# A change to a kernel

A Trainium2 kernel in Tile for eight cores. Each change is traced through the code before it is run; then its result is given, and at the end why.

## The inputs

From the reference program:

~~~python
D_MODEL = 1024
BATCH = 1
SEQ = 2048
DEPTH = 2
CHUNK = 64
PLE_DIM = 256
N_A = DEPTH // 2
N_B = DEPTH - N_A
POOL_WINDOWS = (2, 4, 8, 16)
N_POOL_GROUPS = len(POOL_WINDOWS)
POOL_GROUP_DIM = D_MODEL // N_POOL_GROUPS
POOL_WMAX = max(POOL_WINDOWS)
SB_HEADS = 16
SB_HEAD_DIM = D_MODEL // SB_HEADS
SB_SCALE = SB_HEAD_DIM ** -0.5
Q_BLOCK = 128
EPS = 1e-6
kernel_name = "yoco_pool_stickbreaking_hybrid"
_drawn_inputs = setup_float32
def setup_float32(seed: int = 0) -> dict:
    key = jax.random.key(0)
    ks = jax.random.split(key, 20)
    D, C = D_MODEL, POOL_GROUP_DIM
    f32 = jnp.float32
    def nrm(k, shape, fan_in, gain=1.0):
        return jax.random.normal(k, shape, f32) * (gain * fan_in ** -0.5)
    def gain(k, shape):
        return 1.0 + 0.05 * jax.random.normal(k, shape, f32)
    return {
        "x": jax.random.normal(ks[0], (BATCH, SEQ, D), f32),
        "p": jax.random.normal(ks[1], (DEPTH, BATCH, SEQ, PLE_DIM), f32),
        "a_norm": gain(ks[2], (N_A, D)),
        "a_w_in": nrm(ks[3], (N_A, D, 2 * D), D),
        "a_w_group": nrm(ks[4], (N_A, N_POOL_GROUPS, C, C), C),
        "a_scale": gain(ks[5], (N_A, D)),
        "a_w_out": nrm(ks[6], (N_A, D, D), D, 0.5),
        "kv_norm": gain(ks[7], (D,)),
        "w_kv": nrm(ks[8], (D, 2 * D), D),
        "k_norm": gain(ks[9], (SB_HEAD_DIM,)),
        "b_norm": gain(ks[10], (N_B, D)),
        "b_w_in": nrm(ks[11], (N_B, D, 2 * D), D),
        "b_q_norm": gain(ks[12], (N_B, SB_HEAD_DIM)),
        "b_w_out": nrm(ks[13], (N_B, D, D), D, 0.5),
        "ple_w": nrm(ks[14], (DEPTH, PLE_DIM, D), PLE_DIM, 0.5),
        "ple_gate_w": nrm(ks[15], (DEPTH, D, D), D),
    }
def setup_float32(seed=0):
    import zlib
    import numpy as np
    out = dict(_drawn_inputs(seed))
    spreads = {}
    factors = {'a_norm': 3.169,
     'a_scale': 4.426,
     'kv_norm': 6.002,
     'k_norm': 8.0,
     'b_norm': 5.954,
     'b_q_norm': 8.0}
    for name, (base, spread) in spreads.items():
        noise = np.random.default_rng([zlib.crc32(name.encode()), seed]).standard_normal(out[name].shape)
        drawn = base * np.exp(spread * noise) if base else spread * noise
        out[name] = __import__('jax').numpy.asarray(drawn.astype(out[name].dtype))
    for name, factor in factors.items():
        out[name] = (out[name] * factor).astype(out[name].dtype)
    return out
def setup_inputs():
    return {k: jnp.asarray(v).astype(jnp.bfloat16) for k, v in setup_float32(0).items()}
~~~

## The kernel

This version passes the check below.

~~~python
import numpy as np
import ml_dtypes
import concourse.bass as bass
import concourse.tile as tile
from concourse import mybir
from contextlib import ExitStack
F32 = mybir.dt.float32
BF16 = mybir.dt.bfloat16
F16 = mybir.dt.float16
I32 = mybir.dt.int32
ACT = mybir.ActivationFunctionType
ALU = mybir.AluOpType
AX = mybir.AxisListType
PSUM = bass.MemoryType.PSUM
D = 1024
KT = 8
EPS = 1e-6
NC = 8
GROUPS = [list(range(8))]
WINDOWS = (2, 4, 8, 16)
def input_shard_spec() -> dict[str, tuple]:
    return {}
SEG = 64
ORD = (0, 4, 1, 5, 2, 6, 3, 7)
def _band_tables():
    t = np.arange(128)[None, :]
    s = np.arange(128)[:, None]
    k = np.arange(16)[:, None]
    th = np.arange(16)[None, :]
    def one(first, segs):
        size = 128 // segs
        main = np.zeros((128, 4, 128), np.float32)
        halo = np.zeros((32, 4, segs, 16), np.float32)
        out = np.zeros((128, 640), np.float32)
        for g, w in enumerate(WINDOWS):
            cnt = np.minimum(t + 1, w) if first else np.full_like(t, w)
            main[:, g] = np.where((s <= t) & (s > t - w) & (s // size == t // size), 1.0 / cnt, 0.0) - (s == t)
            if not first:
                for x in range(segs):
                    lo = 16 * (x + 2 - segs)
                    halo[lo:lo + 16, g, x] = np.where(k - 16 > th - w, 1.0 / w, 0.0)
        out[:, 0:512] = main.reshape(128, 512)
        out[:32, 512:512 + 64 * segs] = halo.reshape(32, 64 * segs)
        return out
    return np.concatenate([one(c == 0, 1) for c in range(NC)] + [one(False, 2)], axis=0)
def _const_table():
    ident = np.eye(128, dtype=np.float32)
    flip = ident[::-1].copy()
    swap = np.roll(ident, SEG, axis=0)
    flip64 = flip @ swap
    p = np.arange(128)[:, None]
    c = np.arange(128)[None, :]
    mask = np.where(c <= p, -1e30, 0.0)
    step = np.where(p == c + 1, 1.0, 0.0) - ident
    ones = np.where(p == 0, 1.0, 0.0) + 0.0 * c
    edge = np.where((p == 0) & (c == 127), 1.0, 0.0)
    bf = np.concatenate([mask, swap @ mask, ident], axis=1).astype(ml_dtypes.bfloat16).view(np.uint16)
    hf = np.concatenate([ident, flip, flip64, swap, step, ones, edge, swap @ step, swap @ ones, swap @ edge],
                        axis=1).astype(np.float16).view(np.uint16)
    return np.concatenate([bf, hf], axis=1).view(ml_dtypes.bfloat16)
def kernel(tc: tile.TileContext, ins: dict, outs: list) -> None:
    nc = tc.nc
    out = outs[0]
    bands_d = nc.inline_tensor(_band_tables().astype(np.float16), name="bands")
    const_d = nc.inline_tensor(_const_table(), name="consts")
    pid = nc.sync.partition_id()
    outer, stage_a = ExitStack(), ExitStack()
    def pool(es, name, bufs, **kw):
        return es.enter_context(tc.tile_pool(name=name, bufs=bufs, **kw))
    cp = pool(outer, "const", 1)
    kp = pool(outer, "keep", 1)
    sp = pool(outer, "small", 2)
    b1p = pool(outer, "b1", 2)
    bk = pool(outer, "b1keep", 1)
    psB = pool(outer, "psB", 2, space=PSUM)
    wa = pool(stage_a, "wA", 1)
    aa = pool(stage_a, "actA", 1)
    psA = pool(stage_a, "psA", 3, space=PSUM)
    consts = cp.tile([128, 13 * 128], BF16, name="consts_sb")
    nc.scalar.dma_start(out=consts[:, 256:512], in_=const_d[:, 256:512])
    ident = consts[:, 256:384]
    masks = [consts[:, 128 * n:128 * n + 128] for n in range(2)]
    (ident16, flip16, flip64, swap16, step16, ones16, edge16, step16s, ones16s, edge16s) = [
        consts[:, 128 * n:128 * n + 128].bitcast(F16) for n in range(3, 13)]
    band_sb = [cp.tile([128, 640], F16, name=f"band{h}") for h in range(2)]
    grow = cp.tile([32, 128], BF16, name="grow")
    hrow = cp.tile([2, 128], BF16, name="hrow")
    for n, src in enumerate([ins["a_norm"][0, :], ins["a_scale"][0, :], ins["b_norm"][0, :], ins["kv_norm"][:]]):
        nc.scalar.dma_start(out=grow[8 * n:8 * n + 8, :], in_=src.rearrange("(kt p) -> kt p", p=128))
    x_sb = [aa.tile([128, D], BF16, name=f"x{h}") for h in range(2)]
    xh_sb = [aa.tile([128, D], BF16, name=f"xo{h}", tag=f"sg{h}") for h in range(2)]
    warm = cp.tile([128, 1], F32, name="warm")
    nc.vector.memset(warm[:], 0.0)
    nc.scalar.activation(warm[:], warm[:], ACT.Sigmoid)
    for h in range(2):
        for q in range(1, 4):
            nc.gpsimd.memset(xh_sb[h][32 * q:32 * q + 32, :], 0.0)
    def rows(dst, src, h):
        if h == 0:
            nc.sync.dma_start(out=dst[:, :], in_=src[bass.ds(pid * 128, 128), :])
        else:
            for x in range(2):
                nc.sync.dma_start(out=dst[64 * x:64 * x + 64, :], in_=src[bass.ds(pid * 64 + 1024 + 512 * x, 64), :])
    def load_x(h):
        rows(x_sb[h], ins["x"][0], h)
        if h == 0:
            prev = (pid + 15) % 16
            nc.sync.dma_start(out=xh_sb[h][0:32, :], in_=ins["x"][0, bass.ds(prev * 128 + 96, 32), :])
        else:
            for x in range(2):
                nc.sync.dma_start(out=xh_sb[h][16 * x:16 * x + 16, :],
                                  in_=ins["x"][0, bass.ds(pid * 64 + 1008 + 512 * x, 16), :])
    def load_w(p_, src, cols, name, splits=1, after=None):
        w = p_.tile([128, src.shape[0] // 128, cols], BF16, tag=name, name=name)
        v = src.rearrange("(kt p) n -> p kt n", p=128)
        step = cols // splits
        for s in range(splits):
            ld = nc.sync.dma_start(out=w[:, :, s * step:(s + 1) * step], in_=v[:, :, s * step:(s + 1) * step])
            if after is not None:
                tc.add_manual_dep(ld.ins, after.ins.name,
                                  mybir.DependencyInfo(mybir.DependencyClass.Sync, mybir.DependencyReason.DATA),
                                  reason="load behind the exchange")
        return w
    load_x(0)
    nc.sync.dma_start(out=band_sb[0][:], in_=bands_d[bass.ds(pid * 128, 128), :])
    w_in = wa.tile([128, KT, 2048], BF16, name="w_in")
    w_in_v = ins["a_w_in"][0].rearrange("(kt p) n -> p kt n", p=128)
    for s in range(4):
        nc.sync.dma_start(out=w_in[:, :, s * 512:(s + 1) * 512], in_=w_in_v[:, :, s * 512:(s + 1) * 512])
        if s == 0:
            load_x(1)
            nc.sync.dma_start(out=band_sb[1][:], in_=bands_d[1024:1152, :])
    w_grp = wa.tile([128, 4, 2, 256], BF16, name="w_grp")
    nc.sync.dma_start(out=w_grp[:], in_=ins["a_w_group"][0].rearrange("g (ct p) d -> p g ct d", p=128))
    w_out = load_w(wa, ins["a_w_out"][0], D, "w_out", 2)
    nc.sync.dma_start(out=consts[:, 512:], in_=const_d[:, 512:])
    nc.sync.dma_start(out=consts[:, 0:256], in_=const_d[:, 0:256])
    p_sb = []
    for h in range(2):
        pt = aa.tile([128, 256], BF16, name=f"p0{h}")
        rows(pt, ins["p"][0, 0], h)
        p_sb.append(pt)
    for n, src in enumerate([ins["k_norm"].rearrange("(o h p) -> o h p", o=1, h=1),
                             ins["b_q_norm"].rearrange("o (h p) -> o h p", h=1)]):
        nc.sync.dma_start(out=hrow[n:n + 1, :].rearrange("o (h p) -> o h p", h=2), in_=src.to_broadcast([1, 2, 64]))
    ple0 = load_w(wa, ins["ple_w"][0], D, "ple0")
    gate0 = load_w(wa, ins["ple_gate_w"][0], D, "gate0", 2)
    w4r = bk.tile([128, KT, 512], BF16, name="w4r", tag="kv")
    w4 = kp.tile([128, KT, 512], F16, name="w4")
    for n, (src, off) in enumerate([
        (ins["b_w_in"][0], 0), (ins["w_kv"], 0), (ins["w_kv"], 1024), (ins["b_w_in"][0], 1024),
    ]):
        v = src.rearrange("(kt p) n -> p kt n", p=128)
        nc.sync.dma_start(out=w4r[:, :, n * 128:(n + 1) * 128], in_=v[:, :, bass.ds(pid * 128 + off, 128)])
    ple1 = load_w(kp, ins["ple_w"][1], D, "ple1")
    p1_sb = []
    for h in range(2):
        pt = kp.tile([128, 256], BF16, name=f"p1{h}")
        rows(pt, ins["p"][1, 0], h)
        p1_sb.append(pt)
    zeros = cp.tile([128, 1], F32, name="zeros")
    nc.gpsimd.memset(zeros[:], 0.0)
    gps0 = psA.tile([128, 1024], BF16, tag="d0", name="gT")
    nc.tensor.transpose(gps0[:, 0:32], grow[:], ident[0:32, 0:32])
    gains = cp.tile([128, 32], F32, name="gains")
    nc.vector.tensor_copy(gains[:], gps0[:, 0:32])
    a_norm, a_scale = gains[:, 0:8], gains[:, 8:16]
    def rsqrt(ss, n, inv, tag):
        v = sp.tile([128, n], F32, name="rs_v", tag=f"{tag}v")
        nc.vector.tensor_scalar(v[:], ss, inv, EPS, op0=ALU.mult, op1=ALU.add)
        y = sp.tile([128, n], I32, name="rs_y", tag=f"{tag}y")
        nc.vector.tensor_scalar(y[:], v[:].bitcast(I32), -0.5, float(0x5F3759DF), op0=ALU.mult, op1=ALU.add)
        yf = y[:].bitcast(F32)
        t = sp.tile([128, n], F32, name="rs_t", tag=f"{tag}t")
        for _ in range(2):
            nc.vector.scalar_tensor_tensor(t[:], yf, -0.5, v[:], op0=ALU.mult, op1=ALU.mult)
            nc.vector.tensor_tensor(t[:], t[:], yf, op=ALU.mult)
            nc.vector.scalar_tensor_tensor(yf, t[:], 1.5, yf, op0=ALU.add, op1=ALU.mult)
        return yf
    def transposes(src, perm, dst_ps, n=KT):
        for kt in range(n):
            nc.tensor.transpose(dst_ps[:, kt * 128:(kt + 1) * 128], src[:, kt * 128:(kt + 1) * 128], perm)
    class Stream:
        def __init__(self, act, ps, sfx):
            self.act, self.ps, self.sfx = act, ps, sfx
            self.n = 0
        def sb(self, shape, dtype, tag, name=None):
            self.n += 1
            return self.act.tile(shape, dtype, tag=f"{tag}{self.sfx}", name=f"{name or tag}{self.sfx}_{self.n}")
        def d(self, dtype=F32):
            self.n += 1
            return self.ps.tile([128, 512 if dtype == F32 else 1024], dtype, tag=f"d{self.sfx}",
                                name=f"d{self.sfx}_{self.n}")
    def gate_stage(S, xa, pt, ple, gate, res, ev=None, add=None):
        xab = S.sb([128, D], BF16, "xab")
        nc.scalar.copy(xab[:], xa[:])
        tps = S.d(BF16)
        transposes(xab, ident, tps)
        xaT = S.sb([128, KT, 128], BF16, "pooT")
        if ev is None:
            nc.vector.tensor_copy(xaT[:].rearrange("p a b -> p (a b)"), tps[:])
        else:
            nc.scalar.copy(xaT[:].rearrange("p a b -> p (a b)"), tps[:])
        pps = S.d(BF16)
        transposes(pt, ident, pps, 2)
        pT = S.sb([128, 2, 128], BF16, "pT")
        nc.scalar.copy(pT[:].rearrange("p a b -> p (a b)"), pps[:, 0:256])
        for n in range(2):
            sl = slice(n * 512, (n + 1) * 512)
            gps = S.d()
            for kt in range(KT):
                nc.tensor.matmul(gps[:], lhsT=xaT[:, kt, :], rhs=gate[:, kt, sl], start=kt == 0, stop=kt == KT - 1)
            sg = S.sb([128, 512], F32, "sg")
            nc.scalar.activation(sg[:], gps[:], ACT.Sigmoid)
            lps = S.d()
            for kt in range(2):
                nc.tensor.matmul(lps[:], lhsT=pT[:, kt, :], rhs=ple[:, kt, sl], start=kt == 0, stop=kt == 1)
            nc.vector.tensor_tensor(sg[:], lps[:], sg[:], op=ALU.mult)
            (add or nc.vector).tensor_tensor(res[:, sl], xa[:, sl], sg[:], op=ALU.add)
    def phase_a(h, S):
        stat = cp.tile([128, 2], F32, name=f"statA{h}")
        nc.vector.memset(stat[:], 1.0)
        junk = S.sb([128, D], BF16, "xab")
        junk2 = S.sb([128, D], BF16, "hn")
        nc.vector.tensor_tensor_reduce(junk[:], x_sb[h][:], x_sb[h][:], 1.0, 0.0, ALU.mult, ALU.add, stat[:, 0:1])
        nc.scalar.activation(junk2[0:32, :], xh_sb[h][0:32, :], ACT.Square, accum_out=stat[0:32, 1:2])
        rA = rsqrt(stat[:], 2, 1.0 / D, f"rA{h}")
        segs = 1 + h
        hw = 640 + 64 * segs
        bs = S.sb([128, 768], F16, "xs")
        nc.vector.tensor_scalar(bs[:, 0:512], band_sb[h][:, 0:512], rA[:, 0:1], None, op0=ALU.mult)
        nc.vector.tensor_scalar(bs[:, 640:hw], band_sb[h][:, 512:hw - 128], rA[:, 1:2], None, op0=ALU.mult)
        nc.vector.tensor_scalar(bs[:, 512:640], ident16, rA[:, 0:1], None, op0=ALU.mult)
        hpT = S.sb([128, KT, 512], F16, "hpT")
        for kt in range(KT):
            ps = S.d()
            nc.tensor.matmul(ps[:], lhsT=x_sb[h][:, kt * 128:(kt + 1) * 128], rhs=bs[:, 0:512],
                             start=True, stop=False, skip_group_check=True)
            nc.tensor.matmul(ps[:].rearrange("p (g t) -> p g t", g=4 * segs)[:, :, 0:16],
                             lhsT=xh_sb[h][:, kt * 128:(kt + 1) * 128],
                             rhs=bs[:, 640:hw].rearrange("p (g t) -> p g t", g=4 * segs),
                             start=False, stop=True, skip_group_check=True)
            if kt % 2:
                nc.scalar.activation(hpT[:, kt, :], ps[:], ACT.Copy, scale=a_norm[:, kt:kt + 1])
            else:
                nc.vector.tensor_scalar(hpT[:, kt, :], ps[:], a_norm[:, kt:kt + 1], None, op0=ALU.mult)
        hT = S.sb([128, KT, 128], F16, "hT")
        for q in range(2):
            tps = S.d()
            for kt in range(4 * q, 4 * q + 4):
                nc.tensor.matmul(tps[:, (kt % 4) * 128:(kt % 4) * 128 + 128], lhsT=x_sb[h][:, kt * 128:(kt + 1) * 128],
                                 rhs=bs[:, 512:640], start=True, stop=True)
            nc.vector.tensor_tensor(hT[:, 4 * q:4 * q + 4, :], tps[:].rearrange("p (a b) -> p a b", a=4),
                                    a_norm[:, 4 * q:4 * q + 4].unsqueeze(2).to_broadcast([128, 4, 128]), op=ALU.mult)
        pooT = S.sb([128, KT, 128], F16, "pooT")
        for half in range(2):
            ps = S.d()
            for c in range(4):
                ct = half * 4 + c
                for kt in range(KT):
                    nc.tensor.matmul(ps[:, c * 128:(c + 1) * 128], lhsT=w_in[:, kt, ct * 128:(ct + 1) * 128],
                                     rhs=hpT[:, kt, (ct // 2) * 128:(ct // 2 + 1) * 128],
                                     start=kt == 0, stop=kt == KT - 1)
            nc.scalar.copy(pooT[:, half * 4:half * 4 + 4, :].rearrange("p a b -> p (a b)"), ps[:])
        zs = S.sb([128, KT, 128], F16, "zs")
        for half in range(2):
            ps = S.d()
            for c in range(4):
                ct = half * 4 + c
                for kt in range(KT):
                    nc.tensor.matmul(ps[:, c * 128:(c + 1) * 128],
                                     lhsT=w_in[:, kt, 1024 + ct * 128:1024 + (ct + 1) * 128],
                                     rhs=hT[:, kt, :], start=kt == 0, stop=kt == KT - 1)
            zsl = zs[:, half * 4:half * 4 + 4, :]
            nc.scalar.activation(zsl.rearrange("p a b -> p (a b)"), ps[:], ACT.Sigmoid)
            for c in range(4):
                ct = half * 4 + c
                nc.vector.scalar_tensor_tensor(zs[:, ct, :], ps[:, c * 128:(c + 1) * 128],
                                               a_scale[:, ct:ct + 1], zs[:, ct, :], op0=ALU.mult, op1=ALU.mult)
        yT = S.sb([128, KT, 128], F16, "hT")
        for half in range(2):
            ps = S.d()
            for c in range(4):
                dt_ = half * 4 + c
                g, dd = dt_ // 2, dt_ % 2
                for ct in range(2):
                    nc.tensor.matmul(ps[:, c * 128:(c + 1) * 128], lhsT=w_grp[:, g, ct, dd * 128:(dd + 1) * 128],
                                     rhs=pooT[:, 2 * g + ct, :], start=ct == 0, stop=ct == 1)
            nc.vector.tensor_tensor(yT[:, half * 4:half * 4 + 4, :].rearrange("p a b -> p (a b)"), ps[:],
                                    zs[:, half * 4:half * 4 + 4, :].rearrange("p a b -> p (a b)"), op=ALU.mult)
        xa = S.sb([128, D], F32, "xa")
        for n in range(2):
            ps = S.d()
            for kt in range(KT):
                nc.tensor.matmul(ps[:], lhsT=yT[:, kt, :], rhs=w_out[:, kt, n * 512:(n + 1) * 512],
                                 start=kt == 0, stop=kt == KT - 1)
            nc.vector.tensor_tensor(xa[:, n * 512:(n + 1) * 512], ps[:], x_sb[h][:, n * 512:(n + 1) * 512], op=ALU.add)
        x1 = kp.tile([128, D], F32, name=f"x1{h}")
        gate_stage(S, xa, p_sb[h], ple0, gate0, x1)
        return x1
    def phase_a_tail(h, S, x1):
        st = sp.tile([128, 1], F32, name=f"st{h}", tag=f"st{h}")
        junk = S.sb([128, D], BF16, "xab")
        nc.scalar.activation(junk[:], x1[:], ACT.Square, accum_out=st[:])
        r1 = rsqrt(st[:], 1, 1.0 / D, f"r1{h}")
        xn = S.sb([128, D], F16, "hn")
        nc.vector.tensor_scalar(xn[:], x1[:], r1[:, 0:1], None, op0=ALU.mult)
        tps = S.d(F16)
        transposes(xn, flip16, tps)
        xs = kp.tile([128, D], F16, name=f"xs{h}")
        nc.scalar.copy(xs[:], tps[:])
        return xs
    def exchange(dst, src, pattern, kind):
        with tc.collective(replica_groups=GROUPS, shared_outs=[dst], sems=1) as cc:
            (recv,) = cc.sems
            inc = cc.remote_dma_broadcast_einops(dst, src, remote_sem=recv, **{kind: pattern})
            cc.wait_inc(recv, inc, acquire=[dst], expected_ns=6500)
    for n in range(4):
        for kt in range(KT):
            gi = 16 if n in (0, 3) else 24
            nc.gpsimd.tensor_scalar(w4[:, kt, n * 128:(n + 1) * 128], w4r[:, kt, n * 128:(n + 1) * 128],
                                    gains[:, gi + kt:gi + kt + 1], 1.0, op0=ALU.mult, op1=ALU.mult)
    kvz = bk.tile([128, 3, 16, 128], F16, name="kv", tag="kv")
    kT, vv, zz = kvz[:, 0], kvz[:, 1], kvz[:, 2]
    qp = bk.tile([128, 16, 2, 128], F16, name="qp")
    qkn = [bk.tile([128, 2, 3, 128], F16, name=f"qkn{n}") for n in range(2)]
    for n in range(2):
        nc.gpsimd.memset(qkn[n][:], 0.0)
    xall = [kp.tile([128, 8, D], F16, name="xall0", tag="xall0"), None]
    x1s = [None, None]
    def rsqrt_ops(eng, ss, n, inv, tag):
        v = sp.tile([128, n], F32, name="rs_v", tag=f"{tag}v")
        y = sp.tile([128, n], I32, name="rs_y", tag=f"{tag}y")
        t = sp.tile([128, n], F32, name="rs_t", tag=f"{tag}t")
        yf = y[:].bitcast(F32)
        ops = [
            lambda: eng.tensor_scalar(v[:], ss, inv, EPS, op0=ALU.mult, op1=ALU.add),
            lambda: eng.tensor_scalar(y[:], v[:].bitcast(I32), -0.5, float(0x5F3759DF), op0=ALU.mult, op1=ALU.add),
        ]
        if eng is nc.gpsimd:
            ops.append(lambda: eng.tensor_scalar(v[:], v[:], -0.5, None, op0=ALU.mult))
        for _ in range(2):
            if eng is nc.gpsimd:
                ops += [
                    lambda: eng.tensor_tensor(t[:], yf, yf, op=ALU.mult),
                    lambda: eng.tensor_tensor(t[:], t[:], v[:], op=ALU.mult),
                    lambda: eng.tensor_scalar(t[:], t[:], 1.5, None, op0=ALU.add),
                    lambda: eng.tensor_tensor(yf, t[:], yf, op=ALU.mult),
                ]
            else:
                ops += [
                    lambda: eng.scalar_tensor_tensor(t[:], yf, -0.5, v[:], op0=ALU.mult, op1=ALU.mult),
                    lambda: eng.tensor_tensor(t[:], t[:], yf, op=ALU.mult),
                    lambda: eng.scalar_tensor_tensor(yf, t[:], 1.5, yf, op0=ALU.add, op1=ALU.mult),
                ]
        return ops, yf
    class B1:
        def __init__(self, g):
            self.g = g
            self.raw = b1p.tile([128, 2, 256], F32, name=f"raw{g}", tag="raw")
            self.sq = b1p.tile([128, 2, 256], F32, name=f"sq{g}", tag="sq", bufs=1)
            self.ps, self.sgz = [None, None], [None, None]
        def mm(self, a, part):
            i = 2 * self.g + a
            if part == 0:
                self.ps[a] = psB.tile([128, 512], F32, tag="d", name=f"b{self.g}{a}")
            for kt in range(4 * part, 4 * part + 4):
                if i < 8:
                    lhsT = xall[0][:, i, kt * 128:(kt + 1) * 128]
                else:
                    lhsT = self.rows[a][:, kt * 128:(kt + 1) * 128]
                self.last = nc.tensor.matmul(self.ps[a][:], lhsT=lhsT,
                                             rhs=w4[:, kt, :], start=kt == 0, stop=kt == KT - 1)
        def pack(self, a):
            i = 2 * self.g + a
            r, c = 2 * (i % 4), 64 if i < 12 else 0
            self.rows = getattr(self, "rows", {})
            self.rows[a] = pa.tile([128, D], F16, name=f"rows{i}", tag="rows", bufs=2)
            nc.gpsimd.tensor_copy(self.rows[a][:].rearrange("p (k r c) -> p k r c", k=KT, r=2),
                                  xall[1][:, r:r + 2, :].rearrange("p r (k c) -> p k r c", k=KT)[:, :, :, c:c + 64])
        def evac(self, a, eng):
            ps, slot = self.ps[a], 15 - 2 * self.g - a
            nc.scalar.copy(self.raw[:, a, :], ps[:, 0:256])
            if eng is nc.vector:
                nc.scalar.activation(self.sq[:, a, :], ps[:, 0:256], ACT.Square)
            nc.scalar.copy(kvz[:, 1:3, slot, :], ps[:, 256:512].rearrange("p (b c) -> p b c", b=2))
            self.sgz[a] = b1p.tile([128, 128], F32, name=f"sgz{self.g}{a}", tag="sgz")
            nc.scalar.activation(self.sgz[a][:], ps[:, 384:512], ACT.Sigmoid)
        def spread(self, a, eng):
            slot, raw = 15 - 2 * self.g - a, self.raw[:, a, :]
            if eng is not nc.vector:
                eng.tensor_tensor(self.sq[:, a, :], raw, raw, op=ALU.mult)
            (nc.gpsimd if self.g > 2 else eng).tensor_tensor(zz[:, slot, :], zz[:, slot, :], self.sgz[a][:], op=ALU.mult)
        def chain(self, eng):
            ssum = sp.tile([128, 8], F32, name=f"ssum{self.g}", tag="ssum")
            ops, rr = rsqrt_ops(eng, ssum[:], 8, 1.0 / 64, "rq")
            self.rr = rr.rearrange("p (a g) -> p a g", a=2)
            return [lambda: nc.vector.tensor_reduce(ssum[:], self.sq[:].rearrange("p a (g d) -> p (a g) d", d=64),
                                                    axis=AX.X, op=ALU.add)] + ops
        def norm(self, eng):
            qk = qkn[self.g % 2]
            for a in range(2):
                flat = qk[:, a].rearrange("p b c -> p (b c)")
                eng.tensor_tensor(
                    flat.rearrange("p (g d) -> p g d", d=64)[:, 0:4:3, :],
                    self.raw[:, a, 0:128].rearrange("p (g d) -> p g d", d=64),
                    self.rr[:, a, 0:2].unsqueeze(2).to_broadcast([128, 2, 64]), op=ALU.mult)
                eng.tensor_tensor(
                    qk[:, a, 2, :].rearrange("p (g d) -> p g d", d=64),
                    self.raw[:, a, 128:256].rearrange("p (g d) -> p g d", d=64),
                    self.rr[:, a, 2:4].unsqueeze(2).to_broadcast([128, 2, 64]), op=ALU.mult)
        def transpose(self):
            self.tps = psB.tile([128, 1024], F16, tag="d", name=f"bt{self.g}")
            for a in range(2):
                for w in range(3):
                    nc.tensor.transpose(self.tps[:, (a * 4 + w) * 128:(a * 4 + w + 1) * 128],
                                        qkn[self.g % 2][:, a, w, :], swap16 if w == 2 and self.g > 3 else ident16)
        def diff(self):
            self.dps = psT.tile([128, 512], F32, tag="t", name=f"dv{self.g}")
            for a in range(2):
                slot, o = 15 - 2 * self.g - a, self.dps[:, (1 - a) * 128:(2 - a) * 128]
                nc.tensor.matmul(o, lhsT=step16 if slot > 7 else step16s, rhs=vv[:, slot, :], start=a == 0, stop=slot == 15,
                                 skip_group_check=True)
                if slot < 15:
                    nc.tensor.matmul(o, lhsT=edge16 if slot > 6 else edge16s, rhs=vv[:, slot + 1, :], start=False, stop=True,
                                     skip_group_check=True)
        def keep_diff(self):
            lo = 14 - 2 * self.g
            nc.scalar.copy(dv[:, lo:lo + 2, :].rearrange("p a b -> p (a b)"), self.dps[:, 0:256])
        def place(self):
            t4 = self.tps[:].rearrange("p (a w t) -> p a w t", a=2, w=4)
            for a in range(2):
                slot = 15 - 2 * self.g - a
                nc.scalar.copy(qp[:, slot], t4[:, a, 0:2, :])
                self.placed = nc.scalar.activation(kT[:, slot, :], t4[:, a, 2, :], ACT.Copy, scale=gqk[:])
        def project_now(self):
            for a in range(2):
                self.mm(a, 0)
                self.mm(a, 1)
                self.evac(a, nc.vector)
                self.spread(a, nc.vector)
            for op in self.chain(nc.vector):
                op()
            self.norm(nc.vector)
    S0, S1 = Stream(aa, psA, "0"), Stream(aa, psA, "1")
    x1s[0] = phase_a(0, S0)
    xs0 = phase_a_tail(0, S0, x1s[0])
    hps = psB.tile([128, 1024], BF16, tag="d", name="hT_")
    nc.tensor.transpose(hps[:, 0:2], hrow[:], ident[0:2, 0:2])
    hg = cp.tile([128, 2], F32, name="hg")
    nc.vector.tensor_copy(hg[:], hps[:, 0:2])
    gqk = cp.tile([128, 1], F32, name="gqk")
    nc.vector.tensor_tensor(gqk[:], hg[:, 0:1], hg[:, 1:2], op=ALU.mult)
    exchange(xall[0][:], xs0[:], "R p f -> S p R f", "repeat")
    x1s[1] = phase_a(1, S1)
    b1s = [B1(0)]
    b1s[0].project_now()
    with tc.issue_after(b1s[0].last.ins):
        xs1 = phase_a_tail(1, S1, x1s[1])
    stage_a.close()
    rt = dict(reuse_waits="tile")
    bp = pool(outer, "B", 1, **rt)
    pP = pool(outer, "attP", 5, **rt)
    pa = pool(outer, "att", 4, **rt)
    pk = pool(outer, "keeps", 7, **rt)
    fp = pool(outer, "fin", 1, **rt)
    psT = pool(outer, "psT", 2, space=PSUM, **rt)
    psO = pool(outer, "psO", 2, space=PSUM, **rt)
    psL = pool(outer, "psL", 2, space=PSUM, **rt)
    xall[1] = bp.tile([128, 8, D], F16, name="xall1", tag="xall1")
    exchange(xall[1][:], xs1[:], "R p f -> S p R f", "repeat")
    dv = bp.tile([128, 16, 128], F16, name="dv")
    ysends = [bp.tile([128, 8, n], F16, name=f"ys{h}") for h, n in enumerate((128, 64, 64))]
    yrecvs = [bp.tile([128, 8, n], F16, name=f"yr{h}") for h, n in enumerate((128, 64, 64))]
    x1hl = [kp.tile([128, D], BF16, name=f"x1hl{n}", tag=f"xs{n}") for n in range(2)]
    class Final:
        def __init__(self, h):
            self.h = h
            self.pl = fp.tile([128, D], F32, name=f"pl{h}", tag=f"pl{h}")
            self.xb = fp.tile([128, D], F32, name=f"xb{h}", tag="xb")
            self.xab = fp.tile([128, D], BF16, name=f"xab{h}", tag="xab")
            self.xaT = fp.tile([128, KT, 128], BF16, name=f"xaT{h}", tag="xaT")
            self.pT = fp.tile([128, 256], BF16, name=f"pT{h}", tag="pT")
            self.res = [fp.tile([128, 512], BF16, name=f"res{h}{n}", tag=f"res{n}") for n in range(2)]
            self.ps = {}
        def embed(self):
            tps = psT.tile([128, 1024], BF16, tag="t", name="pt")
            transposes(p1_sb[self.h], ident, tps, 2)
            nc.scalar.copy(self.pT[:], tps[:, 0:256])
        def ple(self, n):
            ps = psB.tile([128, 512], F32, tag="d", name=f"ple{self.h}{n}")
            for kt in range(2):
                nc.tensor.matmul(ps[:], lhsT=self.pT[:, kt * 128:(kt + 1) * 128], rhs=ple1[:, kt, n * 512:(n + 1) * 512],
                                 start=kt == 0, stop=kt == 1)
            nc.scalar.copy(self.pl[:, n * 512:(n + 1) * 512], ps[:])
        def mm(self, what, n, k0, k1):
            if k0 == 0:
                self.ps[what, n] = psB.tile([128, 512], F32, tag="d", name=f"{what}{self.h}{n}")
            ps = self.ps[what, n]
            for kt in range(k0, k1):
                if what == "bo":
                    lhsT, rhs = yrecvs[self.h][:, kt, :], b_out
                else:
                    lhsT, rhs = self.xaT[:, kt, :], gate1
                nc.tensor.matmul(ps[:], lhsT=lhsT, rhs=rhs[:, kt, n * 512:(n + 1) * 512],
                                 start=kt == 0, stop=kt == KT - 1)
        def resid(self, n):
            sl = slice(n * 512, (n + 1) * 512)
            nc.vector.tensor_tensor(self.xb[:, sl], self.ps["bo", n][:], x1s[self.h][:, sl], op=ALU.add)
            nc.gpsimd.tensor_copy(self.xab[:, sl], self.xb[:, sl])
        def turn(self, n):
            tps = psT.tile([128, 1024], BF16, tag="t", name="xt")
            transposes(self.xab[:, n * 512:(n + 1) * 512], ident, tps, 4)
            nc.scalar.copy(self.xaT[:, 4 * n:4 * n + 4, :].rearrange("p a b -> p (a b)"), tps[:, 0:512])
        def close(self, n):
            sl = slice(n * 512, (n + 1) * 512)
            eng = nc.gpsimd
            sg = fp.tile([128, 512], F32, name=f"sg{self.h}{n}", tag=f"sg{n}")
            nc.scalar.activation(sg[:], self.ps["gt", n][:], ACT.Sigmoid)
            eng.tensor_tensor(sg[:], self.pl[:, sl], sg[:], op=ALU.mult)
            eng.tensor_tensor(self.res[n][:], self.xb[:, sl], sg[:], op=ALU.add)
        def gather(self):
            h = self.h
            every = kp.tile([128, 2, 8, 512], BF16, name=f"every{h}", tag="xall0")
            ev = [every[:, n] for n in range(2)]
            with tc.collective(replica_groups=GROUPS, shared_outs=[every[:]], sems=2) as cc:
                incs = [cc.remote_dma_broadcast_einops(ev[n], self.res[n][:], remote_sem=cc.sems[n],
                                                       repeat="R p f -> S p R f") for n in range(2)]
                for n in range(2):
                    cc.wait_inc(cc.sems[n], incs[n], acquire=[ev[n]], expected_ns=4000)
            for n in range(2):
                nc.sync.dma_start(out=out[0, h * 1024:(h + 1) * 1024, n * 512:(n + 1) * 512]
                                  .rearrange("(r p) f -> p r f", p=128), in_=ev[n])
    class FinalT:
        def __init__(self, x):
            self.x = x
            self.pl = fp.tile([128, 512], F32, name=f"plT{x}", tag="sg1")
            self.xaT = fp.tile([128, 8, 64], BF16, name=f"xaTT{x}", tag="res0")
            self.sg = fp.tile([128, 512], F32, name=f"sgT{x}", tag="sg0")
            self.resT = fp.tile([128, 8, 64], BF16, name=f"resT{x}", tag="res1")
            self.rs = fp.tile([128, 2, 256], BF16, name=f"rs{x}", tag="rs")
        def group(self, ps, q, lhs, rhs, start, stop):
            c = ORD[q] * 128
            for n, (w, r) in enumerate(zip(lhs, rhs)):
                nc.tensor.matmul(ps[:, q * 64:q * 64 + 64], lhsT=w[:, c:c + 128], rhs=r, start=start and n == 0,
                                 stop=stop and n == len(lhs) - 1, skip_group_check=True)
        def pre_ple(self):
            ps = psB.tile([128, 512], F32, tag="d", name=f"plT{self.x}_")
            lo = 64 * self.x
            for q in range(8):
                self.group(ps, q, [ple1[:, kt, :] for kt in range(2)],
                           [pT1[:, kt * 128 + lo:kt * 128 + lo + 64] for kt in range(2)], q == 0, True)
            nc.scalar.copy(self.pl[:], ps[:])
        def pre_x(self):
            self.xps = psB.tile([128, 512], F32, tag="d", name=f"xps{self.x}")
            sel = ident[:, 64 * self.x:64 * self.x + 64]
            for q in range(8):
                self.group(self.xps, q, [w[:] for w in x1hl], [sel, sel], q == 0, False)
        def bout(self, q0, q1):
            yr = yrecvs[1 + self.x]
            for q in range(q0, q1):
                self.group(self.xps, q, [b_out[:, kt, :] for kt in range(KT)], [yr[:, kt, :] for kt in range(KT)],
                           False, True)
        def xT(self, half, copy):
            copy(self.xaT[:, 4 * half:4 * half + 4, :].rearrange("p a b -> p (a b)"),
                 self.xps[:, 256 * half:256 * half + 256])
        def gt(self, q0, q1, k0, k1):
            if q0 == 0 and k0 == 0:
                self.gps = psB.tile([128, 512], F32, tag="d", name=f"gps{self.x}")
            for q in range(q0, q1):
                self.group(self.gps, q, [gate1[:, ORD[k], :] for k in range(k0, k1)],
                           [self.xaT[:, k, :] for k in range(k0, k1)], q == 0 and k0 == 0, k1 == KT)
        def sig(self, half):
            sl = slice(256 * half, 256 * half + 256)
            nc.scalar.activation(self.sg[:, sl], self.gps[:, sl], ACT.Sigmoid)
        def close(self, half, eng):
            sl = slice(256 * half, 256 * half + 256)
            eng.tensor_tensor(self.sg[:, sl], self.pl[:, sl], self.sg[:, sl], op=ALU.mult)
            nc.vector.tensor_tensor(self.resT[:, 4 * half:4 * half + 4, :].rearrange("p a b -> p (a b)"),
                                    self.xps[:, sl], self.sg[:, sl], op=ALU.add)
        def outT(self, half):
            tps = psT.tile([128, 1024], BF16, tag="t", name="ot")
            for m in range(2):
                q = 4 * half + 2 * m
                nc.tensor.transpose(tps[:, m * 128:m * 128 + 128],
                                    self.resT[:, q:q + 2, :].rearrange("p a b -> p (a b)"), ident)
            nc.scalar.copy(self.rs[:, half, :], tps[:, 0:256])
        def gather(self):
            base = 1024 + 512 * self.x
            every = kp.tile([128, 2, 8, 256], BF16, name=f"everyT{self.x}", tag="xall0")
            with tc.collective(replica_groups=GROUPS, shared_outs=[every[:]], sems=2) as cc:
                incs = [cc.remote_dma_broadcast_einops(every[:, n], self.rs[:, n, :], remote_sem=cc.sems[n],
                                                       repeat="R p f -> S p R f") for n in range(2)]
                for n in range(2):
                    cc.wait_inc(cc.sems[n], incs[n], acquire=[every[:, n]], expected_ns=2500)
            for n in range(2):
                for nh in range(2):
                    c = nh * 512 + n * 256
                    (nc.sync, (nc.sync, nc.scalar)[self.x])[nh].dma_start(
                        out=out[0, base:base + 512, c:c + 256].rearrange("(r p) f -> p r f", p=64),
                        in_=every[64 * nh:64 * nh + 64, n])
    def split(n, most):
        k = -(-n // most)
        return [n // k + (1 if x < n % k else 0) for x in range(k)]
    class Tile16:
        def __init__(self, i):
            self.i, self.slot, self.nblk = i, 15 - i, i + 1
            self.P, self.ops = [None, None], None
            self.aT = {}
        def logits(self, hd, b0, nb):
            if b0 == 0:
                self.P[hd] = pP.tile([128, 2048], F16, name=f"P{self.i}{hd}", tag="P")
            w, sl = nb * 128, self.slot + b0
            l = psL.tile([128, 512], F32, tag="l", name="l")
            nc.tensor.matmul(l[:, 0:w], lhsT=qp[:, self.slot, hd, :],
                             rhs=kT[:, sl:sl + nb, :].rearrange("p a b -> p (a b)"),
                             start=True, stop=b0 > 0, skip_group_check=True)
            if b0 == 0:
                nc.tensor.matmul(l[:, 0:128], lhsT=ident, rhs=masks[self.i // 8], start=False, stop=True, skip_group_check=True)
            keep = pk.tile([128, 512], F32, tag="keep", name="keep")
            nc.scalar.activation(keep[:, 0:w], l[:, 0:w], ACT.Sigmoid, scale=-0.125)
            return keep
        def scan(self, hd, b0, nb, l):
            w, p0, P = nb * 128, b0 * 128, self.P[hd]
            nc.vector.tensor_tensor_scan(P[:, p0:p0 + w], l[:, 0:w], zeros[:].to_broadcast([128, w]),
                                         1.0 if b0 == 0 else P[:, p0 - 1:p0], op0=ALU.mult, op1=ALU.add)
        def flip(self, hd, done, n):
            tps = psT.tile([128, 1024], F16, tag="t", name="t")
            P, c0 = self.P[hd], done * 128
            for b in range(n):
                nc.tensor.transpose(tps[:, b * 128:(b + 1) * 128], P[:, c0 + b * 128:c0 + (b + 1) * 128], ident16)
            aT = pa.tile([128, 1024], F16, name=f"aT{self.i}{hd}{done}", tag="aT")
            nc.scalar.copy(aT[:, 0:n * 128], tps[:, 0:n * 128])
            self.aT[hd, done] = aT
        def pv(self, hd, done, n):
            if self.ops is None:
                self.ops = psO.tile([128, 128], F32, tag="o", name=f"o{self.i}")[:]
                nc.tensor.matmul(self.ops, lhsT=ones16 if self.i < 8 else ones16s, rhs=vv[:, self.slot, :], start=True, stop=False,
                                 skip_group_check=True)
            aT = self.aT[hd, done]
            for b in range(n):
                nc.tensor.matmul(self.ops[:, hd * 64:hd * 64 + 64], lhsT=aT[:, b * 128:(b + 1) * 128],
                                 rhs=dv[:, self.slot + done + b, hd * 64:hd * 64 + 64],
                                 start=False, stop=done + b == self.nblk - 1, skip_group_check=True)
        def gate(self):
            self.yrow = pa.tile([128, 128], F16, name=f"yrow{self.i}", tag="yrow")
            nc.vector.tensor_tensor(self.yrow[:], self.ops, zz[:, self.slot, :], op=ALU.mult)
        def turn(self):
            self.ty = psT.tile([128, 1024], F16, tag="t", name="ty")
            nc.tensor.transpose(self.ty[:, 0:128], self.yrow[:], flip16 if self.i < 8 else flip64)
        def send(self):
            if self.i < 8:
                nc.scalar.copy(ysends[0][:, self.i, :], self.ty[:, 0:128])
            else:
                r = 2 * (self.i % 4)
                nc.scalar.copy(ysends[self.i // 4 - 1][:, r:r + 2, :].rearrange("p a b -> p (a b)"), self.ty[:, 0:128])
    pieces, start_of = [], {}
    for i in range(16):
        start_of[i] = len(pieces)
        tile_i, parts, done, b0 = Tile16(i), split(i + 1, 4), 0, 0
        for x, nb in enumerate(parts):
            b0 += nb
            end = (done, b0 - done) if x % 2 or x == len(parts) - 1 or i == 15 else None
            for hd in range(2):
                pieces.append((tile_i, hd, b0 - nb, nb, end))
            done = b0 if end else done
    N = len(pieces)
    at = {}
    def later(k, fn, *args):
        at.setdefault(k, []).append((fn, args))
    def place_b1(g, steps, chain0, per, t_step):
        box, eng = [], nc.vector if g < 5 else nc.gpsimd
        def start():
            box.append(B1(g))
            b1s.append(box[0])
        def quarter(x):
            box[0].mm(x // 2, x % 2)
        early = steps[0] - (5 if g > 3 else 0)
        later(early, start)
        if g > 3:
            later(early, lambda: box[0].pack(0))
            later(early + 2, lambda: box[0].pack(1))
        for x, k in enumerate(steps):
            later(k, quarter, x)
            if x % 2:
                later(k + 1, lambda a: box[0].evac(a, eng), x // 2)
                later(k + 2, lambda a: box[0].spread(a, eng), x // 2)
        ops = []
        def chain_step(first):
            if first:
                ops.extend(box[0].chain(eng))
            for _ in range(per if eng is nc.vector else 9):
                if ops:
                    ops.pop(0)()
        k = chain0
        for x in range(0, 9, per if eng is nc.vector else 5):
            later(k, chain_step, x == 0)
            k += 1
        later(k, lambda: box[0].norm(nc.gpsimd))
        later(t_step, lambda: box[0].transpose())
        later(t_step, lambda: box[0].diff())
        later(t_step + 1, lambda: box[0].place())
        later(t_step, lambda: box[0].keep_diff())
    for g in range(1, 3):
        b1s.append(B1(g))
        b1s[g].project_now()
        b1s[g - 1].transpose()
        b1s[g - 1].place()
        b1s[g - 1].diff()
        b1s[g - 1].keep_diff()
    b_out = load_w(bp, ins["b_w_out"][0], D, "b_out", after=b1s[1].placed)
    gate1 = load_w(bp, ins["ple_gate_w"][1], D, "gate1", after=b1s[1].placed)
    later(3, lambda: b1s[2].transpose())
    later(3, lambda: b1s[2].diff())
    later(4, lambda: b1s[2].place())
    later(3, lambda: b1s[2].keep_diff())
    place_b1(3, [0, 1, 2, 4], 6, 3, 11)
    place_b1(4, [5, 6, 7, 8], 11, 2, 18)
    place_b1(5, [10, 12, 14, 16], 20, 1, 28)
    place_b1(6, [20, 22, 24, 26], 31, 1, 38)
    place_b1(7, [30, 33, 36, 39], 45, 1, 54)
    def split_x1():
        nc.gpsimd.tensor_copy(x1hl[0][:], x1s[1][:])
        nc.gpsimd.tensor_tensor(x1hl[1][:], x1s[1][:], x1hl[0][:], op=ALU.subtract)
    def embed():
        tps = psT.tile([128, 1024], BF16, tag="t", name="pt")
        transposes(p1_sb[1], ident, tps, 2)
        nc.scalar.copy(pT1[:], tps[:, 0:256])
    def turn_y(x):
        exchange(yrecvs[x][:], ysends[x][:], "R p S f -> S p R f", "rearrange")
    pT1 = bp.tile([128, 256], BF16, name="pT1")
    later(3, split_x1)
    later(38, embed)
    later(start_of[8] + 9, turn_y, 0)
    later(start_of[12] + 11, turn_y, 1)
    later(N + 5, turn_y, 2)
    fin0 = Final(0)
    k = 40
    for fn in [lambda: fin0.embed(), lambda: fin0.ple(0), lambda: fin0.ple(1)]:
        later(k, fn)
        k += 1
    for n in range(2):
        for q in range(4):
            later(k, fin0.mm, "bo", n, 2 * q, 2 * q + 2)
            k += 1
        later(k + 1, fin0.resid, n)
    for n in range(2):
        later(k + 2, fin0.turn, n)
        k += 1
    for n in range(2):
        for q in range(4):
            later(k + 1, fin0.mm, "gt", n, 2 * q, 2 * q + 2)
            k += 1
        later(k + 1, fin0.close, n)
    later(k + 3, fin0.gather)
    f = FinalT(0)
    k += 2
    later(k, f.pre_ple)
    later(k + 1, f.pre_x)
    for x in range(4):
        later(k + 2 + x, f.bout, 2 * x, 2 * x + 2)
    later(k + 4, f.xT, 0, nc.scalar.copy)
    later(k + 6, f.xT, 1, nc.scalar.copy)
    for x in range(4):
        later(k + 7 + x, f.gt, 2 * x, 2 * x + 2, 0, 8)
    later(k + 12, f.sig, 0)
    later(k + 13, f.sig, 1)
    later(k + 14, f.close, 0, nc.vector)
    later(k + 15, f.close, 1, nc.vector)
    later(k + 16, f.outT, 0)
    later(k + 17, f.outT, 1)
    later(k + 17, f.gather)
    last = FinalT(1)
    k = N + 5
    later(k, last.pre_ple)
    later(k, last.pre_x)
    later(k, last.bout, 0, 8)
    later(k, last.xT, 0, nc.scalar.copy)
    later(k, last.xT, 1, nc.vector.tensor_copy)
    later(k, last.gt, 0, 8, 0, 4)
    later(k, last.gt, 0, 4, 4, 8)
    later(k, last.sig, 0)
    later(k, last.close, 0, nc.vector)
    later(k, last.gt, 4, 8, 4, 8)
    later(k, last.sig, 1)
    later(k, last.outT, 0)
    later(k, last.close, 1, nc.vector)
    later(k, last.outT, 1)
    later(k, last.gather)
    with tc.manual_schedule(engines={mybir.EngineType.PE, mybir.EngineType.Activation, mybir.EngineType.DVE,
                                     mybir.EngineType.Pool}):
        ls = {}
        ahead = 0
        for k in range(-2, N + 12):
            while ahead < min(N, k + 3 + min(4, max(0, k // 8))):
                t, hd, b0, nb, _ = pieces[ahead]
                ls[ahead] = t.logits(hd, b0, nb)
                ahead += 1
            if 0 <= k < N:
                t, hd, b0, nb, end = pieces[k]
                t.scan(hd, b0, nb, ls.pop(k))
                if end is not None:
                    later(k + 1, t.flip, hd, *end)
                    later(k + 3, t.pv, hd, *end)
                    if hd == 1 and sum(end) == t.nblk:
                        g = k + (5, 7, 9, 9 if t.i < 14 else (7 if t.i < 15 else 4))[t.i // 4]
                        later(g, t.gate)
                        later(g + 1, t.turn)
                        later(g + 1, t.send)
            for fn, args in at.pop(k, []):
                fn(*args)
        assert not at, at
    outer.close()
~~~

## The check

Each version is built for the chip and then run in the instruction-level simulator with its race detector on. The run must end, and the outputs must be finite and agree with the reference within bounds. A version can fail by a data race, a semaphore race, a deadlock, NaN or inf, wrong values, a read of memory that it has not written, or a refusal by the build. The simulator fills memory that was never written with NaN and refuses most reads of bytes that still belong to an earlier tile. Tile gives a tile its slot at its first write; tiles of one tag take their slots in the order in which the code first writes them, while other ready work may be reordered; a deadlock over slots is found when the kernel is built.

## Change 1, to the kernel above

~~~diff
--- before.py
+++ after.py
@@ -730,12 +730,12 @@
         exchange(yrecvs[x][:], ysends[x][:], "R p S f -> S p R f", "rearrange")
     pT1 = bp.tile([128, 256], BF16, name="pT1")
     later(3, split_x1)
-    later(38, embed)
-    later(start_of[8] + 9, turn_y, 0)
-    later(start_of[12] + 11, turn_y, 1)
+    later(33, embed)
+    later(start_of[8] + 6, turn_y, 0)
+    later(start_of[12] + 6, turn_y, 1)
     later(N + 5, turn_y, 2)
     fin0 = Final(0)
-    k = 40
+    k = 36
     for fn in [lambda: fin0.embed(), lambda: fin0.ple(0), lambda: fin0.ple(1)]:
         later(k, fn)
         k += 1
@@ -743,15 +743,15 @@
         for q in range(4):
             later(k, fin0.mm, "bo", n, 2 * q, 2 * q + 2)
             k += 1
-        later(k + 1, fin0.resid, n)
+        later(k + 2, fin0.resid, n)
     for n in range(2):
-        later(k + 2, fin0.turn, n)
+        later(k + 3, fin0.turn, n)
         k += 1
     for n in range(2):
         for q in range(4):
-            later(k + 1, fin0.mm, "gt", n, 2 * q, 2 * q + 2)
+            later(k + 2, fin0.mm, "gt", n, 2 * q, 2 * q + 2)
             k += 1
-        later(k + 1, fin0.close, n)
+        later(k + 2, fin0.close, n)
     later(k + 3, fin0.gather)
     f = FinalT(0)
     k += 2
@@ -803,7 +803,7 @@
                     later(k + 1, t.flip, hd, *end)
                     later(k + 3, t.pv, hd, *end)
                     if hd == 1 and sum(end) == t.nblk:
-                        g = k + (5, 7, 9, 9 if t.i < 14 else (7 if t.i < 15 else 4))[t.i // 4]
+                        g = k + {7: 5, 11: 5, 14: 6, 15: 4}.get(t.i, (5, 7, 9, 9)[t.i // 4])
                         later(g, t.gate)
                         later(g + 1, t.turn)
                         later(g + 1, t.send)
~~~

### Trace

1. The diff, hunk by hunk.
 - Hunk 1: `embed` moves from trip 38 to 33 (psT tag "t", `pT1`). `turn_y` 0 moves from `start_of[8] + 9` to `+ 6`, and `turn_y` 1 from `start_of[12] + 11` to `+ 6` (`ysends`, `yrecvs` and their receive semaphores). The base of `fin0` moves from 40 to 36, which moves psB tag "d".
 - Hunk 2: offsets of `resid`, `turn`, the "gt" `mm` and `close` grow by one relative to k. The gather keeps `k + 3`, and the start of `FinalT(0)` moves with k.
 - Hunk 3: the gate trip g changes for tiles 7, 11 and 14 (psO, `yrow`, psT, `ysends`). No shape, dtype or engine changes.

2. Trip numbers. `split(i + 1, 4)` gives 1 part for i 0-3, 2 for 4-7, 3 for 8-11 and 4 for 12-15, with two pieces per part. So `start_of` is 0, 2, 4, 6, 8, 12, 16, 20, 24, 30, 36, 42, 48, 56, 64, 72 and N = 80.

3. Does the first exchange leave before tile 7 has sent? Tile 7 ends at piece 23. Its last `pv` is at 26, gate at 23 + 5 = 28, `turn` and `send` at 29, and `turn_y` 0 at 24 + 6 = 30. Tile 6 ends at 19, with gate 26 and send 27. All eight rows of `ysends[0]` are written first in program order. Closed.

4. Does the second? Tile 11 ends at piece 47: last `pv` 50, gate 52, send 53, `turn_y` 1 at 54. Tile 10 ends at 41: gate 50, send 51. Closed. Tile 14 ends at 71: last `pv` 74, gate 77, send 78. Tile 15 keeps gate 83, send 84 and exchange 85.

5. psO has two buffers. Tile 8 first uses `pv` at 29 (piece 26), after tile 6's gate at 26. Tile 12 first uses it at 53 (piece 50), after tile 10's gate at 50. Tile 15 first uses it at 75, after tile 13's gate at 72. The gate changes only release slots earlier, so this closes.

6. psT: `embed` at 33 writes a "t" tile and copies it out in the same call. `diff` and `keep_diff` are registered together, and so are `turn` and `send`. Each "t" tile is therefore drained before the next calls in the list. `pT1` is written at 33 and first read by `pre_ple` much later. Closed.

7. The new `fin0` trips: `embed` 36, `ple(0)` 37, `ple(1)` 38; bo 0 at 39-42 with `resid` 45; bo 1 at 43-46 with `resid` 49; `turn` 50 and 51; gt 0 at 51-54 with `close` 55; gt 1 at 55-58 with `close` 59; gather 60. `yrecvs[0]` is read from 39, after the exchange at 30 whose `wait_inc` acquires it. `resid` 0 at 45 and 1 at 49 precede the turns at 50 and 51.

8. psB is opened by `psB = pool(outer, "psB", 2, space=PSUM)`, and every user carries `tag="d"`: two slots. The B1 users with `place_b1(7, [30, 33, 36, 39], 45, 1, 54)` are `quarter(2)` at 36, which is `mm(1, 0)` and creates `ps[1]`; `quarter(3)` at 39, which is `mm(1, 1)` and finishes it; and `evac` at 40, its last reader. So that tile holds a slot over trips 36-40. `place_b1(6, ..., 38)` writes its `tps` at 38, and `place`, the only reader, runs at 39.

9. Question: do the moved `ple` tiles still find a slot? Before the change `ple(0)` was at 41, after both releases. Now, in the order of first write:
 - 36: group 7 `ps[1]` takes slot A.
 - 37: `ple(0)` takes slot B and frees it by `nc.scalar.copy(self.pl...)` in the same call.
 - 38: group 6's `transpose()` takes slot B. It was registered by `place_b1(6)` before the `fin0` loop, so it comes first.
 - 38: `ple(1)` asks for a third tile. A and B are both held.

10. Can either slot come free in time? Slot B is freed by `place`, two pairs of instructions on ScalarE, called at 39. ScalarE's order at trip 38 is `keep_diff`, then the copy at the end of `ple(1)`; `place` comes only at 39. The copy in `ple(1)` waits for the matmuls of `ple(1)`, and those wait for a slot. So on ScalarE the release stands behind an instruction that needs the release.

11. Slot A is freed by `evac` at 40, which needs the matmuls of `mm(1, 1)` at 39. Those stand on TensorE after the `ple(1)` matmuls at 38, and `evac` is again behind the `ple(1)` copy on ScalarE. The Trainium skill's PSUM page says the ScalarE queue is strict FIFO and that matmuls keep program order, so nothing in hardware lets either pass.

12. Could the scheduler lift `place` over the `ple(1)` copy? The loop runs inside `with tc.manual_schedule(engines={...PE, ...Activation, ...DVE, ...Pool})`, which names both engines of the cycle, so the code's order stands for them. Slots go to tiles of a tag in the order of the code's first writes, so `ple(1)` must also get its slot before bo 0. The list order at 38 is fixed by registration: `transpose`, `diff`, `keep_diff`, `ple(1)`. The cycle is `ple(1)` matmul → slot → `place` → ScalarE order → `ple(1)` copy → `ple(1)` matmul.

13. The remaining psB places. At 54 group 7's `tps` meets only gt 0, since bo 1 was released at 49. At 55 the list holds `place`, then `close(0)`, then the first gt 1 matmuls: both releases come first. At 59 `close(1)` is registered before `pre_ple`. These places close with two live tiles.

14. Weighing. The exchanges, gates and psT moves hold. The fault is three live tiles in the two-slot tag "d" at trip 38, with each release behind the instruction that needs it on engines of fixed order. It does not depend on timing, and a slot deadlock of this kind is found when the kernel is built, before any value or race can be examined. The forecast is a deadlock at `ple(1)` of `fin0`.

Verdict before the run: it deadlocks (chance of passing: 5 in 100).

### Result

The version deadlocked.

~~~text
concourse.bass_interp.DeadlockException: Deadlock detected!
Tile ple01_2113 (needed by I-2114, InstMatmult from kernel.py::493) is waiting for a slot of tag 'd' of pool 'psB' (bufs=2); all of that tag's slots are held by b71_2059, bt6_2100.
If the tiles on a line above must be live at the same time, raise bufs= for their tag or give some of them another tag.
Core 0, ins I-2115, InstMatmult from kernel.py::493 deadlocked waiting for instruction I-2114, InstMatmult from kernel.py::493 to start in instruction I-2115
Core 0, ins I-2116, InstTensorCopy from kernel.py::495 deadlocked waiting for instruction I-2115, InstMatmult from kernel.py::493 to complete in instruction I-2116
Core 0, ins I-2119, InstMatmult from kernel.py::642 deadlocked waiting for instruction I-2115, InstMatmult from kernel.py::493 to start in instruction I-2119
Core 0, ins I-2120, InstMatmult from kernel.py::642 deadlocked waiting for instruction I-2119, InstMatmult from kernel.py::642 to start in instruction I-2120
Core 0, ins I-2121, InstMatmult from kernel.py::642 deadlocked waiting for instruction I-2120, InstMatmult from kernel.py::642 to start in instruction I-2121
Core 0, ins I-2123, InstMatmult from kernel.py::615 deadlocked waiting for instruction I-2121, InstMatmult from kernel.py::642 to start in instruction I-2123
Core 0, ins I-2125, InstActivation from kernel.py::621 deadlocked waiting for instruction I-2123, InstMatmult from kernel.py::615 to complete in instruction I-2125
Core 0, ins I-2125, InstActivation from kernel.py::621 deadlocked waiting for instruction I-2116, InstTensorCopy from kernel.py::495 to start in instruction I-2125
Core 0, ins I-2127, InstTensorCopy from kernel.py::434 deadlocked waiting for instruction I-2125, InstActivation from kernel.py::621 to start in instruction I-2127
Core 0, ins I-2128, InstActivation from kernel.py::435 deadlocked waiting for instruction I-2127, InstTe
~~~

## Trying a fix

Steps 9 and 10 found it: `ple01_2113`, needed by matmul I-2114, waits while `b71_2059` and `bt6_2100` hold both "d" slots at trip 38. `k = 36` set it off. Both `ple` tiles must finish before trip 38, while bo 0 must stay at 39, behind `place`.

~~~diff
--- before.py
+++ after.py
@@ -736,8 +736,9 @@
     later(N + 5, turn_y, 2)
     fin0 = Final(0)
-    k = 36
+    k = 35
     for fn in [lambda: fin0.embed(), lambda: fin0.ple(0), lambda: fin0.ple(1)]:
         later(k, fn)
         k += 1
+    k += 1
     for n in range(2):
         for q in range(4):
~~~

`embed` runs at 35, `ple(0)` at 36 after group 7 creates `ps[1]`, and `ple(1)` at 37. Both drain slot B before group 6's transposes at 38. bo 0 stays at 39, after `place` frees B; bo 1 at 43 takes A, freed at 40. Every later trip is unchanged, and counts at 51, 54, 55, 59 and 60 stay within two. The remaining risk is a race that the build failure hid around the earlier exchanges; it looks small. Chance of passing: 91 in 100.

The patched version passed the check.

The pass confirms that the new `ple` trips remove the slot cycle and that no second fault hid behind it; it was not run on a chip. The patch cures the fault and keeps the earlier exchanges and gates, which no run tested alone. It gives up only `ple(1)` directly before bo 0. "Both `ple` tiles must finish before trip 38" is too strong: `ple(1)` at 39, between `place` and bo 0, also fits two slots.

## Why change 1 failed

The rule that decides the case is one of engine order: a third live tile of a two-slot tag cannot wait for releases that stand, on engines whose order `tc.manual_schedule` fixes, behind its own instructions or behind instructions that wait for them. Before the change `k = 40` put `ple(0)` and `ple(1)` at trips 41 and 42, after `place` at 39 and `evac` at 40.

On a chip. The build stops while the instructions are being ordered, so no program exists and nothing reaches a chip.

The trace in hindsight. Steps 8 to 12 hold and decided the case. The result bears out step 12: `place` was not lifted over the copy that ends `ple(1)`.

The recount of steps 2 to 7 and 13 agrees: N = 80, sends at 29 and 53 before exchanges at 30 and 54, gather at 60. The patched version keeps those exchange and gate moves, and every `fin0` trip from bo 0 at 39 onward. The trace named no second fault, and the run shows none.

To carry over. When calls move to earlier trips of a manually ordered schedule, list the first write and last read of every tile sharing their PSUM tag at the new trips. Where a new first write would make more than `bufs` tiles live, look at the releases that the code places after it. One that stands behind the waiting write, or behind an instruction that needs that write, on an engine of fixed order cannot free the slot for that write; one that stands behind neither, and needs nothing that stands behind them, can still run.
